# A change to a kernel

A Trainium2 kernel in Tile. Each change is traced through the code before it is run; then its result is given, and at the end why.

## The inputs

From the reference program:

~~~python
D_MODEL = 1024
BATCH = 1
SEQ = 256
DEPTH = 1
GRID_W = 64
CTX_LEN = 256
MLA_HEADS = 8
MLA_NOPE = 64
MLA_ROPE = 32
MLA_QK = MLA_NOPE + MLA_ROPE
MLA_V = 64
Q_LORA = 384
KV_LORA = 256
NA_HEADS = 8
NA_DIM = 64
NA_WIN_H = 8
NA_WIN_W = 16
MIX_WIDTH = MLA_HEADS * MLA_V + NA_HEADS * NA_DIM
Q_COLS = Q_LORA + NA_HEADS * NA_DIM
KV_COLS = KV_LORA + MLA_ROPE + 2 * NA_HEADS * NA_DIM
N_GROUPS = 4
EXPERTS_PER_GROUP = 4
N_EXPERTS = N_GROUPS * EXPERTS_PER_GROUP
TOP_K_IN_GROUP = 2
D_EXPERT = 512
Q_BLOCK = 128
ROPE_THETA = 10000.0
NORM_EPS = 1e-6
MASK_VALUE = -1e30
CHUNK = 64
MEM_LEN = 256
CONV_DIM = D_MODEL
CONV_WIDTH = 3
SB_HEADS = 16
SB_HEAD_DIM = 64
SB_DIM = SB_HEADS * SB_HEAD_DIM
SB_BLOCK = 128
X_HEADS = 4
X_HEAD_DIM = 256
X_DIM = X_HEADS * X_HEAD_DIM
N_BRANCH = 3
D_FF = 4 * D_MODEL
EPS = 1e-6
IN_SPLITS = [CONV_DIM, CONV_DIM, CONV_DIM, SB_DIM, SB_DIM, SB_DIM, X_DIM, N_BRANCH * D_MODEL]
IN_COLS = int(sum(IN_SPLITS))
_drawn_inputs = setup_inputs
def setup_inputs(seed=0):
    out = dict(first_inputs(seed))
    for name, value in second_inputs(seed + 1).items():
        if name != "x":
            out[name + "_2"] = value
    return out
def setup_inputs(seed=0):
    import zlib
    import numpy as np
    out = dict(_drawn_inputs(seed))
    spreads = {}
    factors = {'norm_attn_g': 8.0,
     'norm_ffn_g': 4.568,
     'q_a_norm_g': 8.0,
     'kv_a_norm_g': 8.0,
     'na_rel_bias': 4.199,
     'b_router_group': 7.813,
     'b_router_expert': 8.0,
     'g_mix_2': 2.999,
     'g_mem_2': 8.0,
     'q_norm_g_2': 8.0,
     'k_norm_g_2': 8.0,
     'g_mlp_2': 13.015}
    for name, (base, spread) in spreads.items():
        noise = np.random.default_rng([zlib.crc32(name.encode()), seed]).standard_normal(out[name].shape)
        drawn = base * np.exp(spread * noise) if base else spread * noise
        out[name] = __import__('jax').numpy.asarray(drawn.astype(out[name].dtype))
    for name, factor in factors.items():
        out[name] = (out[name] * factor).astype(out[name].dtype)
    return out
~~~

## The kernel

This version passes the check below. Parts that the changes do not touch are left out, as marked.

~~~python
from collections import deque
from contextlib import ExitStack
import numpy as np
import concourse.bass as bass
import concourse.tile as tile
from concourse import mybir
F32 = mybir.dt.float32
F32R = mybir.dt.float32r
BF = mybir.dt.bfloat16
I32 = mybir.dt.int32
AF = mybir.ActivationFunctionType
OP = mybir.AluOpType
AX = mybir.AxisListType
# ... lines 14 to 27 left out
C_ID, C_U, C_COS, C_SIN, C_NAM, C_IOTA, C_LT = 0, 128, 256, 288, 320, 384, 448
NC_ = 464
def host_consts():
# ... lines 31 to 35 left out
    for t in range(2):
        pos = p + 128 * t
# ... lines 38 to 48 left out
def prep(inp):
    f = {k: np.asarray(v) for k, v in inp.items()}
    a = {}
    a["consts"] = host_consts()
    a["pk"] = np.zeros((128, 128), np.float32)
    a["pk"][:NPK] = np.concatenate([f[n].reshape(r, 128) for n, r in _PK])
    f4 = f["norm_ffn_g"].reshape(2, 128, 4).transpose(0, 2, 1)
    a["pk"][PKC["norm_ffn_g"][0]:PKC["norm_ffn_g"][0] + 8] = f4.reshape(8, 128)
    rb = f["na_rel_bias"][0]
    pad = np.zeros((8, 15, 128), rb.dtype)
    pad[:, :, 48:79] = rb[:, :, ::-1]
    a["relpad"] = pad
    a["wr"] = np.ascontiguousarray(np.concatenate([f["w_router_group"][0], f["w_router_expert"][0]], axis=1))
    a["br"] = np.ascontiguousarray(np.concatenate([f["b_router_group"], f["b_router_expert"]], axis=1))
    a["bmod"] = np.ascontiguousarray(f["b_mod"].reshape(12, 512)[[0, 6, 4, 1, 7, 5, 2, 8, 10, 3, 9, 11]].reshape(4, 3, 512))
    a["fng"] = np.ascontiguousarray(f["final_norm_g"].reshape(1, 1024))
    a["x"], a["ctx"], a["mem"] = f["x"][0], f["ctx"][0], f["mem_2"][0]
    for n in ["w_mod", "w_in", "w_uq", "w_ukv", "w_out", "w_gate", "w_up", "w_down", "w_in_2", "w_conv_out_2",
              "w_sb_out_2", "w_mem_kv_2", "w_x_out_2", "w_out_2", "w_up_2", "w_down_2"]:
        a[n] = f[n][0]
    return {k: np.ascontiguousarray(v) for k, v in a.items()}
class Job:
    def __init__(self, pieces, n, lhs=None, evac=None, acc=None, start=True, stop=True, rhs=None, width=256):
        self.pieces, self.n, self.lhs, self.evac, self.acc = pieces, n, lhs, evac, acc
        self.start, self.stop, self.rhs, self.width = start, stop, rhs, width
def body(tc, d, out, dbg=None, stop=None):
    nc = tc.nc
    V, A, G, T = nc.vector, nc.scalar, nc.gpsimd, nc.tensor
    es = ExitStack()
    cp = es.enter_context(tc.tile_pool(name="cst", bufs=1))
    sp = es.enter_context(tc.tile_pool(name="slots", bufs=1))
    pp = es.enter_context(tc.tile_pool(name="ps", bufs=4, space=bass.MemoryType.PSUM))
    dp = es.enter_context(tc.tile_pool(name="dram", bufs=1, space=bass.MemoryType.DRAM))
# ... lines 82 to 85 left out
    def take(shape, dt=F32, name="t"):
        assert free, ("no slot for", name, [o[1].name if hasattr(o[1], "name") else o[2] for o in owner.values()])
        i = free.popleft()
        uid[0] += 1
        t = sp.tile(shape, dt, name=f"{name}_{uid[0]}", tag=f"s{i}")
        owner[id(t)] = (i, t, name)
        return t
    def give(*ts):
        for t in ts:
            free.append(owner.pop(id(t))[0])
    def bank(tag="b"):
        uid[0] += 1
        return pp.tile([128, 512], F32, name=f"{tag}_{uid[0]}", tag=tag)
# ... lines 99 to 101 left out
    def pump():
        while plan and len(loaded) < lim[0] and len(free) > lim[1]:
            load_next()
    def keep(n):
        lim[:] = [99, n]
        pump()
    def load_next():
        key, shape, src = plan.popleft()
        t = take(shape, F32, "raw")
        loaded[key] = t
# ... lines 112 to 115 left out
    def raw(key):
        while key not in loaded:
            assert plan, key
            load_next()
        return loaded[key]
    def raw_done(key):
        give(loaded.pop(key))
# ... lines 123 to 128 left out
    def plan_w(key, w, K, c0, n, r0=0):
# ... lines 130 to 132 left out
        while k < nk:
            m = min(4, nk - k)
            kk = (key, k)
            plan.append((kk, [128, m, n], kpn(w[r0 + k * 128:r0 + (k + m) * 128, c0:c0 + n])))
            ps.append((kk, m))
            k += m
        return ps
    la = [2]
    flip = [0]
    class Stream:
        def __init__(self):
            self.g = []
            self.prepared = {}
            self.pos = 0
            self.nprep = 0
            self.hold = None
        def add(self, job):
            k = 0
            tot = sum(m for _, m in job.pieces)
            for key, m in job.pieces:
                a = 0
                while a < m:
                    kg = min(2, m - a)
                    self.g.append((job, key, a, k, kg, k == 0, k + kg == tot, a + kg == m))
                    a += kg
                    k += kg
            job.end = len(self.g)
        def prep(self, i):
            job, key, a, k, kg, first, last, done = self.g[i]
            r = raw(key)
            s = take([128, 2, kg, job.n], F32R, "split")
            src = r[:, a:a + kg, :]
            flip[0] += 1
            if flip[0] % 4 == 0:
                V.tensor_copy(s[:, 0], src)
            else:
                A.activation(s[:, 0], src, AF.Copy)
            V.tensor_tensor(s[:, 1], src, s[:, 0].bitcast(F32), op=OP.subtract)
            if done:
                raw_done(key)
                pump()
            self.prepared[i] = s
        def step(self):
            i = self.pos
            end = len(self.g) if self.hold is None else self.hold
            while self.nprep <= min(i + la[0], end - 1):
                self.prep(self.nprep)
                self.nprep += 1
            job, key, a, k, kg, first, last, done = self.g[i]
            s = self.prepared.pop(i)
            if job.rhs is not None:
                self.step_w(job, s, k, kg, first, last)
                give(s)
                pump()
                self.pos += 1
                return
            if first:
                job.accs = job.acc() if job.acc else [bank("acc")[:, :job.n] for _ in job.lhs]
            for m, (hi, lo) in enumerate(job.lhs):
                for kk in range(kg):
                    for j, (x, w) in enumerate(((hi, 0), (lo, 0), (hi, 1))):
                        T.matmul(job.accs[m], x(k + kk), s[:, w, kk, :],
                                 start=job.start and first and kk == 0 and j == 0,
                                 stop=job.stop and last and kk == kg - 1 and j == 2)
                if last and job.evac:
                    job.evac(m, job.accs[m])
# ... lines 199 to 204 stand in the diff
            if first:
                job.accs = job.acc() if job.acc else [bank("acc") for _ in range(nb // per)]
            for b in range(nb):
                bk = job.accs[b // per]
                for hi, lo in job.rhs:
                    o = wd * (b % per)
                    for kk in range(kg):
                        for j, (x, w) in enumerate(((hi, 0), (lo, 0), (hi, 1))):
                            T.matmul(bk[:, o:o + wd], s[:, w, kk, 128 * b:128 * b + 128], x(k + kk),
                                     start=first and b % per == 0 and kk == 0 and j == 0,
                                     stop=last and kk == kg - 1 and j == 2, skip_group_check=True)
                if last and (b + 1) % per == 0:
                    job.evac(b // per, bk)
        def ahead(self, n):
            while self.nprep < min(self.pos + n, len(self.g)):
                self.prep(self.nprep)
                self.nprep += 1
        def run(self, job=None):
            end = job.end if job else len(self.g)
            while self.pos < end:
                self.step()
        def gen(self, job=None):
            end = job.end if job else len(self.g)
            while self.pos < end:
                self.step()
                yield
    S = Stream()
    def lhs_of(hi, lo, toks):
        return [((lambda k, t=t: hi[:, k, t:t + 128]), (lambda k, t=t: lo[:, k, t:t + 128])) for t in toks]
    def interleave(main, *others):
        acc = [0.0] * len(others)
        live = [True] * len(others)
        for _ in main:
            for i, (g, r) in enumerate(others):
                acc[i] += r
                while live[i] and acc[i] >= 1:
                    acc[i] -= 1
                    live[i] = next(g, StopIteration) is not StopIteration
        for i, (g, r) in enumerate(others):
            if live[i]:
                for _ in g:
                    pass
    def interleave_n(main, side, r):
        acc = 0.0
        for _ in main:
            acc += r
            while acc >= 1:
                acc -= 1
                next(side)
    def pipeline(n, stages, lags):
        mx = max(lags)
        for t in range(n + mx):
# ... lines 257 to 259 left out
            yield
    ndbg = [0]
    def dump(name, ap):
        if dbg is not None and name in dbg:
            nc.sync.dma_start(dbg[name], ap)
    cst = cp.tile([128, NC_], F32, name="cst")
    pkr = cp.tile([128, 128], F32, name="pkr")
# ... lines 267 to 269 left out
    nc.sync.dma_start(cst, d["consts"])
    nc.sync.dma_start(pkr, d["pk"])
    ident = cst[:, C_ID:C_ID + 128]
    Um = cst[:, C_U:C_U + 128]
    A.preload_act_table_set("natural_log_exp_and_others")
    br = cp.tile([128, 20], F32, name="br")
    wr = cp.tile([128, 8, 20], F32, name="wr")
# ... lines 277 to 285 left out
    def ld_x(t):
        nc.sync.dma_start(t, d["x"].rearrange("(t p) d -> p t d", p=128))
        nc.sync.dma_start(br, bass.AP(tensor=d["br"].tensor, offset=d["br"].offset, ap=[[0, 128], [1, 20]]))
# ... lines 289 to 293 left out
    def ld_bm(t):
        G.memset(t, 0.0)
# ... lines 296 to 320 left out
    def ld_bias(hh):
        def f(t):
            for r in range(2):
                for h in range(4):
# ... lines 325 to 327 left out
                    G.dma_start(t[64 * r:64 * r + 64, h], src)
# ... lines 329 to 362 left out
    xnd = dp.tile([128, 2, 1024], F32, name="xnd")
# ... lines 364 to 383 left out
    pump()
    ones = cp.tile([128, 128], F32, name="ones")
    V.memset(ones, 1.0)
    junk = [cp.tile([128, 1024], BF, name="junkA", tag="junk")]
    cols = cp.tile([128, NPK], F32, name="cols")
    b = bank()
    T.transpose(b[:, 0:128], pkr, ident)
    V.tensor_copy(cols, b[:, 0:NPK])
    def col(name, i=0, n=None):
        o, r = PKC[name]
        n = r - i if n is None else n
        return cols[:, o + i:o + i + n]
    negL = cp.tile([128, 128], F32R, name="negL")
    V.tensor_scalar(negL, Um, -1.0, None, op0=OP.add)
    onesr = cp.tile([128, 128], F32R, name="onesr")
    V.tensor_scalar(onesr, Um, 0.0, 1.0, op0=OP.mult, op1=OP.add)
    negO = cp.tile([128, 128], F32R, name="negO")
    V.tensor_scalar(negO, Um, 0.0, -1.0, op0=OP.mult, op1=OP.add)
    identb = cp.tile([128, 128], BF, name="identb")
    V.tensor_copy(identb, ident)
    Umb = cp.tile([128, 128], BF, name="Umb")
    V.tensor_copy(Umb, Um)
    onesb = cp.tile([128, 128], BF, name="onesb")
    V.memset(onesb, 1.0)
    maskb = cp.tile([128, 128], BF, name="maskb")
    V.tensor_scalar(maskb, negL.bitcast(F32), 1e30, None, op0=OP.mult)
    def smal(shape, name, dt=F32, bufs=1):
# ... lines 411 to 419 stand in the diff
            for i, c in enumerate(bias):
                h = slice(n // 2 * i, n // 2 * i + n // 2)
                V.tensor_scalar(v[:, h], ss[:, h], 1.0 / D, c, op0=OP.mult, op1=OP.add)
        A.activation(t, v, AF.Ln)
        A.activation(r, t, AF.Exp, scale=-0.5)
        if between:
            between()
        V.tensor_tensor(t, r, r, op=OP.mult)
        V.tensor_tensor(t, t, v, op=OP.mult)
        V.tensor_scalar(t, t, -0.5, 1.5, op0=OP.mult, op1=OP.add)
        V.tensor_tensor(r, r, t, op=OP.mult)
        return r
    def sumsq(acc, src):
        A.activation(junk[0][:, :src.shape[-1]], src, AF.Square, accum_out=acc)
    def trans_bank(srcs, tag="b"):
        bk = bank(tag)
        for i, s in enumerate(srcs):
            p, m = s.shape[0], s.shape[1]
            T.transpose(bk[0:m, i * 128:i * 128 + p], s, ident)
        return bk
    def transposed_pairs(src, nk):
        for kp in range(nk // 2):
            bk = trans_bank([src(tt, 2 * kp + kk) for kk in range(2) for tt in range(2)])
            yield 2 * kp, bk.rearrange("p (k t) -> p k t", k=2)
    def hilo(hi, lo, src, gain=None):
        if gain is None:
            A.activation(hi, src, AF.Copy)
            V.tensor_tensor(lo, src, hi.bitcast(F32), op=OP.subtract)
        else:
            A.activation(hi, src, AF.Copy if isinstance(gain, float) else AF.Identity, scale=gain)
            V.scalar_tensor_tensor(lo, src, gain, hi.bitcast(F32), op0=OP.mult, op1=OP.subtract)
    ssm = smal([128, 2], "ssm")
    def mem_T(src, hi, lo):
        for k0 in range(0, 8, 4):
            bks = [bank(), bank()]
            for kk in (0, 2):
                for k in (kk, kk + 1):
                    for tt in range(2):
                        o = 256 * (k // 2) + 128 * tt
                        T.transpose(bks[k % 2][:, o:o + 128], src[:, tt, (k0 + k) * 128:(k0 + k + 1) * 128], ident)
                for k in (kk, kk + 1):
                    bk = bks[k % 2][:, 256 * (k // 2):256 * (k // 2) + 256]
                    hilo(hi[:, k0 + k], lo[:, k0 + k], bk, col("g_mem_2", k0 + k, 1))
                yield
    memTh, memTl = take([128, 8, 256], F32R, "memTh"), take([128, 8, 256], F32R, "memTl")
    rmem = smal([128, 2], "rmem")
    ktmp = take([128, 2, 1024], F32, "ktmp")
    mkT = take([128, 8, 256], F32, "mkT")
    ssk = [smal([128, 2, 2], f"ssk{c}") for c in range(2)]
    def ev_memk(c):
        def f(m, ps):
            A.activation(ktmp[:, m, 512 * c:512 * c + 512], ps, AF.Identity, scale=rmem[:, m:m + 1])
# ... lines 472 to 474 left out
            if m == 1:
                r = rstd_of(ssk[c].rearrange("p a b -> p (a b)"), 256, f"rk{c}")
# ... lines 477 to 482 left out
    def memk_T(c):
        for k0, bk in transposed_pairs(lambda tt, k: ktmp[:, tt, 512 * c + k * 128:512 * c + k * 128 + 128], 4):
            for kk in range(2):
                A.activation(mkT[:, 4 * c + k0 + kk], bk[:, kk], AF.Identity, scale=col("k_norm_g_2", kk, 1))
    mlhs = lhs_of(memTh, memTl, (0, 128))
    mvt = {0: take([128, 2, 512], F32, "mvt")}
    def ev_memv(c):
        def f(m, ps):
            A.activation(mvt[c][:, m, :], ps, AF.Identity, scale=rmem[:, m:m + 1])
# ... lines 492 to 496 left out
    S.hold = len(S.g)
    la[0] = 1
    for i, _ in enumerate(mem_T(mem, memTh, memTl)):
        if i == 0:
            S.ahead(1)
        else:
            S.step()
    la[0] = 2
    for tt in range(2):
        sumsq(ssm[:, tt:tt + 1], mem[:, tt, :])
    give(mem)
    V.tensor_copy(rmem, rstd_of(ssm, 1024, "rmem0"))
    S.step()
    e16 = smal([128, 16], "e16")
    cc = cols[:, 0:16]
    A.activation(e16, cc, AF.Exp, scale=-1.0)
    V.tensor_scalar(e16, e16, 1.0, None, op0=OP.add)
    V.reciprocal(e16, e16)
    V.tensor_tensor(e16, e16, cc, op=OP.mult)
# ... lines 516 to 564 left out
    for tt in range(2):
# ... lines 566 to 568 left out
    la[0] = 1
    S.step()
    la[0] = 0
    for _ in mr:
# ... lines 573 to 583 left out
    la[0] = 1
# ... lines 585 to 591 left out
    def mod_T():
        for kp in range(4):
            for r, nm, src in ((1, "c", ctxt), (0, "x", xn)):
# ... lines 595 to 601 left out
                hi, lo = [h_of(w, 2 * kp, 256 if nm == "x" else 0, 256, 2) for w in range(2)]
# ... lines 603 to 659 left out
    J_wo = []
    rt = cp.tile([128, 4, 64], F32, name="rt", tag="rt")
    def rope(x1, x2, h, V=V):
# ... lines 663 to 665 left out
        for tt in range(2):
# ... lines 667 to 674 left out
    S.hold = J_nv.end
    for i, _ in enumerate(mod_T()):
# ... lines 677 to 681 left out
    la[0] = 2
# ... lines 683 to 703 left out
    bias = [raw("bias0"), raw("bias1")]
# ... lines 705 to 709 left out
    S.hold = J_ukv[1].end
# ... lines 711 to 720 left out
    a2 = smal([128, 8], "a2")
# ... lines 722 to 726 left out
    def router_const():
        b = bank("acc")
        for k in range(8):
            T.matmul(b[:, 0:20], sh2[:, k:k + 1].to_broadcast([128, 128]), wr[:, k, :], start=(k == 0), stop=(k == 7),
                     skip_group_check=True)
        V.tensor_tensor(br, br, b[:, 0:20], op=OP.add)
# ... lines 733 to 771 left out
    oTh = take([128, 8, 256], F32R, "oTh")
    oTl = take([128, 8, 256], F32R, "oTl")
# ... lines 774 to 778 left out
    def at_s0(i):
        p, j, tt = units[i]
        if p >= 4:
            if j:
                return
            abk[i], abk[i + 1] = bank(), bank()
            for jj in range(2):
                r = slice(64 * jj, 64 * jj + 64)
                T.matmul(abk[i + jj], nqT[r, p - 4, tt * 128:(tt + 1) * 128], nkT[r, p - 4, :], start=True, stop=True)
        else:
            b = abk[i] = bank("acc" if j else "b")
            T.matmul(b, st["qT"][0:96, 2 * p + j, tt * 128:(tt + 1) * 128], kT[p // 2][0:96, (2 * p + j) % 4, :],
                     start=True, stop=True)
    def at_s1(i):
        p, j, tt = units[i]
        b = abk[i]
        if p >= 4:
            bt = bias[(p - 4) // 2][:, 2 * (p % 2) + j, 2 - 2 * tt:6 - 2 * tt, ::-1]
            lv = b[:, 256:512].rearrange("p (e n) -> p e n", e=4)
            V.tensor_tensor(lv, lv, bt, op=OP.add)
        s = sm[:, i % 4]
        V.tensor_reduce(s[:, 0:1], b, AX.X, OP.max, negate=True)
        A.activation(P4[:, i % 4], b, AF.Exp, bias=s[:, 0:1], accum_out=s[:, 1:2])
# ... lines 802 to 807 left out
        p, j, tt = units[i]
# ... lines 809 to 811 left out
    def at_s3(i):
        p, j, tt = units[i]
        if j == 0 or tt == 0:
            return
        b = bank("acc")
        for m in range(4):
            for jj in range(2):
                vv = st["nv"][:, m, (2 * (p - 4) + jj) * 64:(2 * (p - 4) + jj) * 64 + 64] if p >= 4 else \
                    st["v"][:, m, (2 * p + jj) * 64:(2 * p + jj) * 64 + 64]
                T.matmul(b[64 * jj:64 * jj + 64, 0:256], vv, PT[p % 2][:, jj, m, :],
                         start=(m == 0), stop=(m == 3), skip_group_check=True)
        hilo(oTh[:, p], oTl[:, p], b[:, 0:256])
        if p == 7:
            give(nqT, nkT, st["nv"])
# ... lines 826 to 828 left out
            pump()
    gb = {}
    bcb = {}
    def bcast_mm(i, g):
        p = 32 * (2 * i + g)
        acc = bcb[i, g] = bank("b" if i else "acc")
        T.matmul(acc, ones[p:p + 1, :], grow[p:p + 1, :], start=True, stop=True)
    def bcast_rows(i, t):
        for g in range(2):
            bcast_mm(i, g)
            A.activation(t[:, g], bcb[i, g], AF.Copy)
    ss2 = smal([128, 2, 2], "ss2")
    def ev_wo(c):
        def f(m, ps):
            s = slice(512 * c, 512 * c + 512)
            V.tensor_tensor(gb[0][:, 2 + m], ps, gb[0][:, c], op=OP.mult)
            V.tensor_tensor(x[:, m, s], x[:, m, s], gb[0][:, 2 + m], op=OP.add)
            sumsq(ss2[:, m, c:c + 1], x[:, m, s])
        return f
    wol = [((lambda k, t=t: oTh[:, (k + 4) % 8, t:t + 128]), (lambda k, t=t: oTl[:, (k + 4) % 8, t:t + 128]))
           for t in (0, 128)]
    J_wo = [Job(P_wo[c], 512, wol, ev_wo(c)) for c in range(2)]
    for j in J_wo:
        S.add(j)
    side = latents()
    n = 0
    for i, _ in enumerate(pipeline(32, [at_s0, at_s1, at_s1b, at_s2, at_s3], [0, 0, 1, 3, 5])):
        if i < 15:
            while n < 1.6 * (i + 1) and side:
                n += 1
                if next(side, StopIteration) is StopIteration:
                    side = None
        elif side:
            for _ in side:
                pass
            side = None
            lim[:] = [99, 3]
        if i == 31:
            S.hold = len(S.g)
            S.ahead(2)
        if i in (33, 34):
            S.step()
    dump("oTh", oTh.bitcast(F32))
    give(st["qT"], *kT, st["v"], P4, *PT)
    lim[:] = [99, 5]
    gb[0] = take([128, 4, 512], F32, "gb")
# ... lines 875 to 881 stand in the diff
        for tt in range(2):
            for k in range(4):
                o = 256 * (k % 2) + 128 * tt
                T.transpose(bks[k // 2][:, o:o + 128], x[:, tt, 512 * c + k:512 * c + 512:4], ident)
        return bks
    def xa_evac(c, bks):
        for k in range(4):
            bk = bks[k // 2][:, 256 * (k % 2):256 * (k % 2) + 256]
            if k < 2:
                V.tensor_scalar(xaT[:, 4 * c + k], bk, a2[:, 4 * c + k:4 * c + k + 1], None, op0=OP.mult)
            else:
                A.activation(xaT[:, 4 * c + k], bk, AF.Identity, scale=a2[:, 4 * c + k:4 * c + k + 1])
    lgb = bank("acc")
    def logits(c, *tts):
        for tt in tts:
            for k in range(4 * c, 4 * c + 4):
                T.matmul(lgb[:, 20 * tt:20 * tt + 20], xaT[:, k, tt * 128:(tt + 1) * 128], wr[:, k, :],
# ... lines 899 to 908 stand in the diff
    def add_x(k, first=False):
        if first:
            yT[k] = bank("acc")
# ... lines 912 to 982 stand in the diff
        D[n] = cp.tile([128, 2, 4, 64], F32R, name=f"D{n}", tag="junk")
        V.tensor_tensor(D[n], iot.to_broadcast([128, 2, 4, 64]), posm[:, :, 4 * n:4 * n + 4, None].to_broadcast([128, 2, 4, 64]),
                        op=OP.is_equal)
    slots_of(0)
    x_lo(xh, xlo, 0, 1)
    t16 = smal([128, 2, 16], "t16")
    ge_ = smal([128, 2, 4], "ge")
    c1 = [smal([128, 2], f"c1_{i}") for i in range(4)]
    V.tensor_scalar(t16, selm, -1.0, -NEG, op0=OP.add, op1=OP.mult)
    V.tensor_reduce(c1[0], lg[:, :, 0:4], AX.X, OP.max)
    V.tensor_tensor(t16, t16, lg[:, :, 4:20], op=OP.add)
    V.tensor_tensor(ge_, lg[:, :, 0:4], c1[0][:, :, None].to_broadcast([128, 2, 4]), op=OP.subtract)
    V.tensor_reduce(c1[1], t16, AX.X, OP.max)
    V.tensor_tensor(t16, t16, c1[1][:, :, None].to_broadcast([128, 2, 16]), op=OP.subtract)
    A.activation(ge_, ge_, AF.Exp)
    A.activation(t16, t16, AF.Exp)
    A.preload_act_table_set("silu_and_others")
    xg = {}
    xh_ = {0: (xh, xlo)}
    def gather(n):
        xh, xlo = xh_[n]
        Dn = [D[n][:, tt].rearrange("p e c -> p (e c)") for tt in range(2)]
        def part(q, bks, i):
            h, tt = (xh, xh, xlo, xlo)[i], i % 2
            for k in range(4):
                T.matmul(bks[k // 2][:, 256 * (k % 2):256 * (k % 2) + 256],
                         h[:, tt, (4 * q + k) * 128:(4 * q + k + 1) * 128], Dn[tt],
                         start=(i == 0 and k % 2 == 0), stop=(i == 3), skip_group_check=True)
        def evac(q, bks):
            for k in range(4 * q, 4 * q + 4):
                bk = bks[(k % 4) // 2][:, 256 * (k % 2):256 * (k % 2) + 256]
                if k in (0, 1, 4, 6):
                    V.tensor_scalar(xg[n][:, k], bk, a2[:, k:k + 1], sh2[:, k:k + 1], op0=OP.mult, op1=OP.add)
                else:
# ... lines 1017 to 1023 stand in the diff
                part(q, bq[q], 3)
                evac(q, bq[q])
            return
        for q in range(2):
            bks = [bank(), bank()]
            for i in range(4):
                part(q, bks, i)
            evac(q, bks)
            yield
    xg[0] = take([128, 8, 256], F32, "xg")
    for _ in gather(0):
        pass
    give(xh, xlo)
    bl = bank()
    T.matmul(bl[:, 0:32], onesb, selc, start=True, stop=True, skip_group_check=True)
    comb = smal([128, 2, 16], "comb")
    V.tensor_reduce(c1[2], ge_, AX.X, OP.add)
    V.tensor_reduce(c1[3], t16, AX.X, OP.add)
    V.tensor_tensor(c1[2], c1[2], c1[3], op=OP.mult)
    V.reciprocal(c1[2], c1[2])
    V.tensor_tensor(comb, t16, c1[2][:, :, None].to_broadcast([128, 2, 16]), op=OP.mult)
    cw3 = smal([128, 2, 16, 3], "cw3", BF)
    crest = smal([128, 2, 16], "crest")
    for i in range(3):
        V.tensor_copy(cw3[:, :, :, i], crest if i else comb)
        if i < 2:
            V.tensor_tensor(crest, crest if i else comb, cw3[:, :, :, i], op=OP.subtract)
    dump("comb", comb)
    fgm = smal([128, 8], "fgm")
    V.tensor_tensor(fgm, col("final_norm_g"), col("g_mix_2"), op=OP.mult)
    cover = smal([128, 2, 16], "cover")
    V.scalar_tensor_tensor(cover, posm, CAP - 1000.0, comb, op0=OP.is_ge, op1=OP.mult)
    tot = smal([128, 16], "tot")
    V.tensor_reduce(tot, bl[:, 0:32].rearrange("p (t e) -> p e t", t=2), AX.X, OP.add)
    V.tensor_reduce(cm, tot, AX.X, OP.max)
    V.tensor_scalar(cm, cm, CAP + 0.5, None, op0=OP.is_gt)
    over = smal([1, 1], "over", I32)
    V.tensor_copy(over, cm[0:1])
    DT = None
    wc = cp.tile([128, 2, 2], F32, name="wc")
    def pair_map():
        return RA[:, 2, 0:192].bitcast(BF).rearrange("p (t e c) -> p t e c", t=2, e=3)
    def map_pair(p):
        Dp = pair_map()
        V.tensor_tensor(Dp[:, :, 0:2], iot.to_broadcast([128, 2, 2, 64]),
                        posm[:, :, 2 * p:2 * p + 2, None].to_broadcast([128, 2, 2, 64]), op=OP.is_equal)
        V.tensor_copy(Dp[:, :, 2], Dp[:, :, 0])
    def slot_weights(p):
        bk = bank()
        Dp = pair_map()
        for s in range(2):
            for tt in range(2):
                T.matmul(bk[:, 6 * s:6 * s + 6], Dp[:, tt, s:s + 2].rearrange("p e c -> p (e c)"),
                         cw3[:, tt, 2 * p:2 * p + 2, :].rearrange("p e i -> p (e i)"),
                         start=(s == 0 and tt == 0), stop=(s == 1 and tt == 1), skip_group_check=True)
        V.tensor_reduce(wc.rearrange("p s e -> p (s e)"), bk[:, 0:12].rearrange("p (s i) -> p s i", i=3), AX.X, OP.add)
    def build_DT(p):
        bk = bank()
        Dp = pair_map()
        for s in range(2):
            for tt in range(2):
                T.matmul(bk[:, (2 * s + tt) * 128:(2 * s + tt + 1) * 128],
                         Dp[:, tt, s:s + 2].rearrange("p e c -> p (e c)"), identb,
                         start=(s == 0 and tt == 0), stop=(s == 1 and tt == 1), skip_group_check=True)
        A.activation(DT, bk, AF.Copy)
    lim[:] = [99, 0]
    pump()
    gu = {}
    def moe_up(e, k0, k1):
        if k0 == 0:
            gu[e] = bank()
        b = gu[e]
        for k in range(k0, k1):
            lt = xg[e // 4][:, k, (e % 4) * 64:(e % 4) * 64 + 64]
            for j, nm in enumerate("ug" if e % 2 else "gu"):
                T.matmul(b[64 * j:64 * j + 64, :], lt, raw((nm, e, k // 4))[:, k % 4, :],
                         start=(k == 0), stop=(k == 7), skip_group_check=True)
            if k % 4 == 3:
                for nm in "gu":
                    raw_done((nm, e, k // 4))
                pump()
    def pair_tiles(p):
        return (gm[:, 2, :], gm[:, 3, :]) if p else (RA[:, 1, :], RA[:, 0, :])
    def moe_act(e):
        b = gu.pop(e)
        sl, hd = pair_tiles(e // 2)
        lo, hi = (slice(64, 128), slice(0, 64)) if e % 2 else (slice(0, 64), slice(64, 128))
        A.activation(sl[lo], b[lo, :], AF.Silu)
        V.tensor_tensor(hd[hi], b[hi, :], sl[lo], op=OP.mult)
    def hT_pair():
        return RA[:, 3, :].rearrange("p (k c) -> p k c", k=4)
    def moe_hT(p):
        hd = pair_tiles(p)[1]
        bk = bank()
        for k in range(4):
            T.transpose(bk[:, 128 * k:128 * k + 128], hd[:, 256 * (k // 2) + k % 2:256 * (k // 2) + 256:2], ident)
        V.tensor_copy(RA[:, 3, :], bk)
    def moe_down(e, evac=True):
        b = bank()
        t = hT_pair()[:, :, 0:64] if e % 2 else hT_pair()[:, :, 64:128]
        for k in range(4):
            for j in range(2):
                dh = j ^ (e % 2)
                T.matmul(b[64 * j:64 * j + 64, :], t[:, k, :], raw(("d", e, k // 2))[:, k % 2, 512 * dh:512 * dh + 512],
                         start=(k == 0), stop=(k == 3), skip_group_check=True)
            if k % 2:
                raw_done(("d", e, k // 2))
        pump()
        if evac:
            moe_out(e, b)
        return b
    def moe_out(e, b):
# ... lines 1136 to 1138 left out
        for r, dh in pd:
            V.scalar_tensor_tensor(RA[r, dh, :], b[r, :], wc[r, dh, e % 2:e % 2 + 1], gm[r, dh], op0=OP.mult, op1=OP.mult)
# ... lines 1141 to 1143 left out
    def moe_comb(p):
        for dh in range(2):
            for w in range(2):
                for i in range(4):
                    k = 4 * dh + i
                    T.matmul(y_of(k), RB[:, w, dh, 128 * i:128 * i + 128], DT[:, 256 * dh:256 * dh + 256],
                             start=False, stop=(p == 7 and w == 1), skip_group_check=True)
# ... lines 1151 to 1154 left out
    def ev_sqk(i, c):
        def f(b, ps):
            V.tensor_tensor(s2["qk"[i]][:, 4 * c + 2 * b:4 * c + 2 * b + 2], ps.rearrange("p (a t) -> p a t", a=2),
                            s2["rb"][:, i:i + 1, :].to_broadcast([128, 2, 256]), op=OP.mult)
        return f
    def ev_sv(c):
        def f(m, ps):
            A.activation(svt[:, m, 512 * c:512 * c + 512], ps, AF.Identity, scale=r12[:, m:m + 1])
        return f
    def ev_xq(c):
        def f(m, ps):
            A.activation(xqs[:, m, 512 * c:512 * c + 512], ps, AF.Identity, scale=r12[:, m:m + 1])
# ... lines 1167 to 1169 left out
    def ev_ch(c):
        def f(b, ps):
            V.tensor_tensor(s2["u"][:, 2 * b:2 * b + 2], ps.rearrange("p (a t) -> p a t", a=2),
                            s2["rb"][:, 2:3, :].to_broadcast([128, 2, 256]), op=OP.mult)
# ... lines 1174 to 1186 left out
    def conv(k):
# ... lines 1188 to 1190 left out
        A.activation(y, u, AF.Identity, scale=wj[2])
        V.scalar_tensor_tensor(y[:, 1:256], u[:, 0:255], wj[1], y[:, 1:256], op0=OP.mult, op1=OP.add)
        V.scalar_tensor_tensor(y[:, 2:256], u[:, 0:254], wj[0], y[:, 2:256], op0=OP.mult, op1=OP.add)
    gates = [None] * 3
    def ev_g(i, c):
        def f(m, ps):
            A.activation(gates[i][:, m, 512 * c:512 * c + 512], ps, AF.Sigmoid, scale=r12[:, m:m + 1])
        return f
    J2 = {}
    for nm, c in O_in2:
        if nm in ("sq", "sk"):
            J2[nm, c] = Job(P_in2[nm, c], 512, evac=ev_sqk(nm == "sk", c), rhs=urhs,
                            acc=(lambda: [bank(), bank()]) if (nm, c) == ("sq", 0) else None)
        elif nm in ("ch", "cc", "cb"):
            J2[nm, c] = Job(P_in2[nm, c], 512, evac={"ch": ev_ch, "cc": ev_cc, "cb": ev_cb}[nm](c), rhs=urhs)
        else:
            J2[nm, c] = Job(P_in2[nm, c], 512, ulhs, ev_g(int(nm[1]), c) if nm[0] == "g" else {"sv": ev_sv, "xq": ev_xq}[nm](c))
        S.add(J2[nm, c])
    i = S.pos
    S.g[i:i + 8] = [S.g[i + j] for j in (0, 1, 2, 4, 5, 3, 6, 7)]
    S.hold = S.pos
    def beyond():
        flag = nc.values_load(over[0:1, 0:1], min_val=0, max_val=1)
        with tc.If(flag > 0, label="over"):
            hbb = take([128, 2048], F32, "hb")
            hb = hbb[:, 0:1024].rearrange("p (t n) -> p t n", t=2)
            hbT = hbb[:, 1024:2048].rearrange("p (k t) -> p k t", k=4)
# ... lines 1218 to 1224 stand in the diff
                    k = k0 + kk
                    V.tensor_scalar(h2T[:, k], bk[:, kk], a2[:, k:k + 1], sh2[:, k:k + 1], op0=OP.mult, op1=OP.add)
            give(xb)
            for e in range(NE):
                wt = {}
                for nm, w in (("g", d["w_gate"]), ("u", d["w_up"])):
                    for kh in range(2):
                        wt[nm, kh] = take([128, 4, 512], F32, "fb")
                        G.dma_start(flat(wt[nm, kh]), runs(w[e][512 * kh:512 * kh + 512, :], 4))
                for tt in range(2):
                    bg, bu = bank(), bank()
                    for nm, b in (("g", bg), ("u", bu)):
                        for k in range(8):
                            T.matmul(b, h2T[:, k, tt * 128:(tt + 1) * 128], wt[nm, k // 4][:, k % 4, :],
                                     start=(k == 0), stop=(k == 7))
                    A.activation(hb[:, tt], bg, AF.Silu)
                    V.scalar_tensor_tensor(hb[:, tt], bu, cover[:, tt, e:e + 1], hb[:, tt], op0=OP.mult, op1=OP.mult)
                for t in wt.values():
                    give(t)
                wd = [take([128, 4, 512], F32, "fb") for _ in range(2)]
                for dh in range(2):
                    G.dma_start(wd[dh], kpn(d["w_down"][e][:, 512 * dh:512 * dh + 512]))
                    G.tensor_tensor(wd[dh], wd[dh], gm[:, dh:dh + 1].to_broadcast([128, 4, 512]), op=OP.mult)
                for k0, bk in transposed_pairs(lambda tt, k: hb[:, tt, k * 128:(k + 1) * 128], 4):
                    A.activation(hbT[:, k0:k0 + 2], bk, AF.Copy)
                for dh in range(2):
                    for i in range(4):
                        for k in range(4):
                            T.matmul(y_of(4 * dh + i), wd[dh][:, k, 128 * i:128 * i + 128], hbT[:, k, :], start=False,
                                     stop=False, skip_group_check=True)
                give(*wd)
            give(hbb, h2T)
        A.preload_act_table_set("silu_and_others")
    for e in range(NE):
# ... lines 1259 to 1269 left out
        if e % 2 == 0:
            if e and e % 4 == 0:
                g = gather(e // 4)
                next(g)
                moe_hT(p - 1)
                next(g)
                give(*xh_[e // 4])
                pump()
# ... lines 1278 to 1281 left out
            else:
# ... lines 1283 to 1286 left out
                else:
                    RA = take([128, 4, 512], F32, "RA")
                    lim[:] = [99, 0]
                    pump()
# ... lines 1291 to 1294 left out
        else:
            moe_up(e, 0, 4)
            if e == 1:
                RB = take([128, 2, 2, 512], F32R, "RB")
                lim[:] = [99, 0]
                pump()
                DT = cp.tile([128, 512], F32R, name="DT", tag="DT")
# ... lines 1302 to 1305 left out
            if e % 4 == 3 and e < 12:
                x_lo(*hl, 0)
                x_hi(hl[0], 1)
# ... lines 1309 to 1314 left out
        if e % 4 == 3:
            give(xg.pop(e // 4))
            if e < 12:
                xg[e // 4 + 1] = take([128, 8, 256], F32, "xg")
            pump()
# ... lines 1320 to 1327 left out
        if e == 12:
            junk[0] = cp.tile([128, 1024], BF, name="junkB", tag="junk")
# ... lines 1330 to 1338 left out
    S.hold = None
# ... lines 1340 to 1364 left out
        for tt in range(2):
# ... lines 1366 to 1370 left out
    la[0] = 2
# ... lines 1372 to 1382 left out
    for tt in range(2):
# ... lines 1384 to 1392 left out
    rb = s2["rb"] = take([128, 3, 256], F32, "rb")
# ... lines 1394 to 1398 left out
    for tt in range(2):
# ... lines 1400 to 1545 left out
    S.hold = None
# ... lines 1547 to 1607 left out
    def ev_up(j):
        def f(i, ps):
# ... lines 1610 to 1613 left out
            hi, lo = [hidT[j][:, w, 2 * i:2 * i + 2, :].rearrange("p a t -> p (a t)") for w in range(2)]
# ... lines 1615 to 1650 left out
    for tt in range(2):
# ... lines 1652 to 1654 left out
    V.tensor_tensor(r5[0], r5_, r5_, op=OP.mult)
# ... lines 1656 to 1679 left out
~~~

## The check

Each version is built for the chip and then run in the instruction-level simulator with its race detector on. The run must end, and the outputs must be finite and agree with the reference within bounds. A version can fail by a data race, a semaphore race, a deadlock, NaN or inf, wrong values, a read of memory that it has not written, or a refusal by the build. The simulator fills memory that was never written with NaN and refuses most reads of bytes that still belong to an earlier tile. Tile gives a tile its slot at its first write; tiles of one tag take their slots in the order in which the code first writes them, while other ready work may be reordered; a deadlock over slots is found when the kernel is built. The race detector takes semaphore waits and drains, with what follows from them, as order. Queue order serves between TensorE's matmuls and transposes, except in the row-tile case below; on another engine it does not order a compute instruction's write after an earlier compute instruction's read, whatever the distance. It also counts as data races, when nothing orders them, two engines on one PSUM bank and 32-partition quadrant, reads included; two matmuls from different row tiles of one tiling mode into one bank and quadrant; and two Pool instructions in which different Q7 cores both read or both write the same 16 partitions, the cores being counted from each operand's start partition. A wait on an engine's compute instruction covers its earlier compute instructions. Most reads of SBUF or PSUM bytes last written under another tensor's name are refused, padding included.

## Change 1, to the kernel above

~~~diff
--- before.py
+++ after.py
@@ -199,6 +199,27 @@
             give(s)
             pump()
             self.pos += 1
+        def by_tile(self, job):
+            i0 = self.pos
+            job.accs = [bank("acc")[:, :job.n] for _ in job.lhs]
+            for m, (hi, lo) in enumerate(job.lhs):
+                for i in range(i0, job.end):
+                    _, key, a, k, kg, first, last, done = self.g[i]
+                    while self.nprep < min(i + la[0] + 1, job.end):
+                        self.prep(self.nprep)
+                        self.nprep += 1
+                    s = self.prepared[i]
+                    for kk in range(kg):
+                        for j, (x, w) in enumerate(((hi, 0), (lo, 0), (hi, 1))):
+                            T.matmul(job.accs[m], x(k + kk), s[:, w, kk, :], start=first and kk == 0 and j == 0,
+                                     stop=last and kk == kg - 1 and j == 2)
+                    if last:
+                        job.evac(m, job.accs[m])
+                    yield m, i - i0
+            for i in range(i0, job.end):
+                give(self.prepared.pop(i))
+            self.pos = job.end
+            pump()
         def step_w(self, job, s, k, kg, first, last):
             nb, wd = job.n // 128, job.width
             per = 512 // wd
@@ -411,9 +432,10 @@
         return cp.tile(shape, dt, name=name, tag=name, bufs=bufs)
     def rstd_of(ss, D, name, bias=None, between=None):
         n = ss.shape[-1]
-        v = smal([128, n], name + "_v")
+        tmp = name if bias is not None or between is None else "rb"
+        v = smal([128, n], tmp + "_v")
         r = smal([128, n], name + "_r")
-        t = smal([128, n], name + "_t")
+        t = smal([128, n], tmp + "_t")
         if bias is None:
             V.tensor_scalar(v, ss, 1.0 / D, EPS, op0=OP.mult, op1=OP.add)
         else:
@@ -875,7 +897,9 @@
     bcast_rows(0, gb[0])
     S.hold = len(S.g)
     S.run(J_wo[0])
-    S.step()
+    bt = S.by_tile(J_wo[1])
+    next(bt)
+    next(bt)
     xaT = take([128, 8, 256], F32, "xaT")
     def xa_T(c):
         bks = [bank() for _ in range(2)]
@@ -899,10 +923,11 @@
                          start=(k == 0 and tt == 0), stop=(k == 7), skip_group_check=True)
     G.dma_start(xnd[:, :, 0:512], x[:, :, 0:512])
     xa_evac(0, xa_T(0))
-    S.step()
+    next(bt)
     keep(2)
     logits(0, 0, 1)
     lim[:] = [99, 5]
+    router_const()
     yT = [None] * 4
     def y_of(k):
         return yT[k % 4][:, 256 * (k // 4):256 * (k // 4) + 256]
@@ -912,71 +937,93 @@
         for tt in range(2):
             T.matmul(y_of(k)[:, tt * 128:(tt + 1) * 128], x[:, tt, k * 128:(k + 1) * 128], ident,
                      start=first and tt == 0, stop=False, skip_group_check=True)
-    la[0] = 4
-    S.run(J_wo[1])
-    la[0] = 2
-    router_const()
-    give(oTh, oTl, gb[0])
-    dump("x2", x)
-    G.dma_start(xnd[:, :, 512:1024], x[:, :, 512:1024])
-    keep(4)
-    xb = xa_T(1)
-    ss2t = smal([128, 2], "ss2t")
-    V.tensor_tensor(ss2t, ss2[:, :, 0], ss2[:, :, 1], op=OP.add)
-    r2 = rstd_of(ss2t, 1024, "r2", between=lambda: xa_evac(1, xb))
-    add_x(0, True)
-    add_x(1, True)
-    logits(1, 0, 1)
-    give(xaT)
-    keep(4)
-    gm = take([128, 4, 512], F32, "gm")
-    xh = take([128, 2, 1024], F32R, "xh")
-    xlo = take([128, 2, 1024], F32R, "xlo")
-    keep(1)
     def fo(t):
         return t.rearrange("p (h j q) -> p h j q", h=2, j=4)
     def fi(t):
         return t.rearrange("p (h q j) -> p h j q", h=2, j=4)
+    r2 = [None, None]
     def x_hi(hi, *tts):
         for tt in tts:
-            A.activation(fo(hi[:, tt]), fi(x[:, tt, :]), AF.Identity, scale=r2[:, tt:tt + 1])
+            A.activation(fo(hi[:, tt]), fi(x[:, tt, :]), AF.Identity, scale=r2[tt])
     def x_lo(hi, lo, *tts):
         for tt in tts:
             for h in range(2):
-                V.scalar_tensor_tensor(fo(lo[:, tt])[:, h], fi(x[:, tt, :])[:, h], r2[:, tt:tt + 1],
+                V.scalar_tensor_tensor(fo(lo[:, tt])[:, h], fi(x[:, tt, :])[:, h], r2[tt],
                                        fo(hi[:, tt].bitcast(F32))[:, h], op0=OP.mult, op1=OP.subtract)
-    x_hi(xh, 0)
     lg = smal([128, 2, 20], "lg")
-    for tt in range(2):
-        V.scalar_tensor_tensor(lg[:, tt], lgb[:, 20 * tt:20 * tt + 20], r2[:, tt:tt + 1], br, op0=OP.mult, op1=OP.add)
-    dump("lg", lg)
-    add_x(2, True)
-    add_x(3, True)
-    bcast_rows(1, gm)
-    x_hi(xh, 1)
     rank = smal([128, 2, 5, 4], "rank")
-    lq = lg.rearrange("p t (g e) -> p (t g) e", g=5)
-    others, own = lq[:, :, None, :].to_broadcast([128, 10, 4, 4]), lq[:, :, :, None].to_broadcast([128, 10, 4, 4])
-    cmp = cp.tile([128, 320], F32, name="cmp", tag="junk")
-    gt, ge = [cmp[:, 160 * i:160 * i + 160].rearrange("p (g i j) -> p g i j", g=10, i=4) for i in range(2)]
-    V.tensor_tensor(ge, others, own, op=OP.is_ge)
-    V.tensor_tensor(gt, others, own, op=OP.is_gt)
-    V.tensor_tensor(ge, ge, cst[:, C_LT:C_LT + 16].rearrange("p (i j) -> p i j", i=4)[:, None].to_broadcast([128, 10, 4, 4]),
-                    op=OP.mult)
-    V.tensor_tensor(gt, gt, ge, op=OP.max)
-    V.tensor_reduce(rank.rearrange("p t g e -> p (t g) e"), gt, AX.X, OP.add)
     goh = smal([128, 2, 4], "goh")
     selm = smal([128, 2, 16], "selm", BF)
-    V.tensor_scalar(goh, rank[:, :, 0], 0.0, None, op0=OP.is_equal)
-    V.scalar_tensor_tensor(selm.rearrange("p t (g e) -> p t g e", g=4), rank[:, :, 1:5], 1.5,
-                           goh[:, :, :, None].to_broadcast([128, 2, 4, 4]), op0=OP.is_lt, op1=OP.mult)
-    bl = bank()
     selc = selm.rearrange("p t e -> p (t e)")
-    T.matmul(bl[:, 0:32], Umb, selc, start=True, stop=False, skip_group_check=True)
-    T.matmul(bl[:, 16:32], onesb, selm[:, 0], start=False, stop=True, skip_group_check=True)
     posm = smal([128, 2, 16], "posm")
     cm = smal([128, 1], "cm")
-    V.scalar_tensor_tensor(posm, selm, -1000.0, bl[:, 0:32].rearrange("p (t e) -> p t e", t=2), op0=OP.mult, op1=OP.add)
+    cmp = rt.rearrange("p a b -> p (a b)")
+    def root(tt):
+        bks = [bank() for _ in range(2)]
+        for k in range(4):
+            T.transpose(bks[k // 2][:, 128 * (k % 2):128 * (k % 2) + 128], x[:, tt, 512 + k:1024:4], ident)
+        t = smal([128, 1], "ss2t")
+        V.tensor_tensor(t, ss2[:, tt, 0:1], ss2[:, tt, 1:2], op=OP.add)
+        def evac():
+            for k in range(4):
+                o, i = xaT[:, 4 + k, tt * 128:(tt + 1) * 128], bks[k // 2][:, 128 * (k % 2):128 * (k % 2) + 128]
+                if k < 2:
+                    V.tensor_scalar(o, i, a2[:, 4 + k:5 + k], None, op0=OP.mult)
+                else:
+                    A.activation(o, i, AF.Identity, scale=a2[:, 4 + k:5 + k])
+        r2[tt] = rstd_of(t, 1024, f"r2{tt}", between=evac)
+    def select(tt):
+        V.scalar_tensor_tensor(lg[:, tt], lgb[:, 20 * tt:20 * tt + 20], r2[tt], br, op0=OP.mult, op1=OP.add)
+        lq = lg[:, tt].rearrange("p (g e) -> p g e", g=5)
+        others, own = lq[:, :, None, :].to_broadcast([128, 5, 4, 4]), lq[:, :, :, None].to_broadcast([128, 5, 4, 4])
+        gt, ge = [cmp[:, 80 * i:80 * i + 80].rearrange("p (g i j) -> p g i j", g=5, i=4)
+                  for i in range(2)]
+        V.tensor_tensor(ge, others, own, op=OP.is_ge)
+        V.tensor_tensor(gt, others, own, op=OP.is_gt)
+        V.tensor_tensor(ge, ge, cst[:, C_LT:C_LT + 16].rearrange("p (i j) -> p i j", i=4)[:, None].to_broadcast([128, 5, 4, 4]),
+                        op=OP.mult)
+        V.tensor_tensor(gt, gt, ge, op=OP.max)
+        V.tensor_reduce(rank[:, tt], gt, AX.X, OP.add)
+        V.tensor_scalar(goh[:, tt], rank[:, tt, 0], 0.0, None, op0=OP.is_equal)
+        V.scalar_tensor_tensor(selm[:, tt].rearrange("p (g e) -> p g e", g=4), rank[:, tt, 1:5], 1.5,
+                               goh[:, tt, :, None].to_broadcast([128, 4, 4]), op0=OP.is_lt, op1=OP.mult)
+    def position(tt):
+        bl = bank()
+        T.matmul(bl[:, 0:16], Umb, selm[:, tt], start=True, stop=(tt == 0), skip_group_check=True)
+        if tt:
+            T.matmul(bl[:, 0:16], onesb, selm[:, 0], start=False, stop=True, skip_group_check=True)
+        V.scalar_tensor_tensor(posm[:, tt], selm[:, tt], -1000.0, bl[:, 0:16], op0=OP.mult, op1=OP.add)
+    next(bt)
+    for m, i in bt:
+        if (m, i) == (1, 0):
+            root(0)
+        if (m, i) == (1, 1):
+            logits(1, 0)
+        if (m, i) == (1, 2):
+            select(0)
+            position(0)
+    la[0] = 2
+    give(oTh, oTl, gb[0])
+    dump("x2", x)
+    G.dma_start(xnd[:, :, 512:1024], x[:, :, 512:1024])
+    keep(3)
+    add_x(0, True)
+    root(1)
+    xh = take([128, 2, 1024], F32R, "xh")
+    xlo = take([128, 2, 1024], F32R, "xlo")
+    x_hi(xh, 0)
+    add_x(1, True)
+    logits(1, 1)
+    give(xaT)
+    gm = take([128, 4, 512], F32, "gm")
+    keep(1)
+    select(1)
+    x_hi(xh, 1)
+    add_x(2, True)
+    bcast_rows(1, gm)
+    dump("lg", lg)
+    position(1)
+    add_x(3, True)
     iot = cst[:, C_IOTA:C_IOTA + 64][:, None, None, :]
     D = {}
     def slots_of(n):
@@ -1017,7 +1064,7 @@
                     A.activation(xg[n][:, k], bk, AF.Identity, scale=a2[:, k:k + 1], bias=sh2[:, k:k + 1])
         if n == 0:
             bq = [[bank(), bank()] for _ in range(2)]
-            for i in range(3):
+            for i in (0, 1, 2):
                 for q in range(2):
                     part(q, bq[q], i)
             for q in range(2):
@@ -1218,7 +1265,7 @@
             xb = take([128, 2, 1024], F32, "xb")
             G.dma_start(xb, xnd)
             for tt in range(2):
-                V.tensor_scalar(xb[:, tt], xb[:, tt], r2[:, tt:tt + 1], None, op0=OP.mult)
+                V.tensor_scalar(xb[:, tt], xb[:, tt], r2[tt], None, op0=OP.mult)
             h2T = take([128, 8, 256], F32, "h2b")
             for k0, bk in transposed_pairs(lambda tt, k: xb[:, tt, 512 * (k // 4) + k % 4:512 * (k // 4) + 512:4], 8):
                 for kk in range(2):
~~~

### Trace

1. The hunks, in diff order.
 - `by_tile`: a generator that runs one job tile by tile. It uses two "acc" banks and holds every split tile to the end.
 - `rstd_of`: scratch tags become `rb_v`/`rb_t` when `between` is given without `bias`.
 - `S.step()` becomes `bt = S.by_tile(J_wo[1])` with two `next`. A third replaces the later step, and `router_const()` moves up.
 - The router block is split per token tile into `root`, `select` and `position`. `r2` becomes a list of two [128,1] tiles, `cmp` moves from tag "junk" to `rt`, and the takes and `keep` calls are reordered.
 - `range(3)` becomes `(0, 1, 2)`, which is the same.
 - `beyond` uses `r2[tt]`.

2. Generator count. `J_wo[1]` has K=1024, hence two pieces of 4 and four groups; say i = 4..7. The yields are (0,0)..(0,3), (1,0)..(1,3). Two `next`, one after `xa_evac(0, ...)`, and one before the loop consume m=0. The loop then sees (1,0)..(1,3) and runs on to `give(self.prepared.pop(i))`. The fourth `next` resumes at i=7, where `last` holds, so `job.evac(0, ...)` is emitted before `root(0)`. `root(0)` reads `x[:, 0, 512+k:1024:4]` and `ss2[:, 0, 0:2]`, and both are written by then.

3. Preparation. Two steps ran inside the attention loop, then `S.run(J_wo[0])` with `la[0]` 2 left `nprep` at 6 and `pos` at 4. At i=4 the bound is min(7,8), so group 6 is prepared. At i=5 group 7 is prepared and its raw is released. For m=1 all four are in `prepared`. Afterwards `pos` = `nprep` = 8, and no stale split stays.

4. Do four held splits exhaust the slots? With `lim[1]` 5 and raws still planned, about 5 are free after `J_wo[0]`. Prep 6 leaves 4. Prep 7 takes one and returns one raw, leaving 4. `xaT` leaves 3, and `keep(2)` loads one, leaving 2. No take falls in m=1. The end gives 4 (6), and the pump goes to 5. `give(oTh, oTl, gb[0])` makes 8, and `keep(3)` leaves 3. `xh` and `xlo` leave 1, `give(xaT)` makes 2, `gm` leaves 1, and `xg` leaves 0. The old order also ended at 0. The slot total itself is in left-out lines.

5. Matmul flags in `by_tile`. `start` is true only for group 4, kk=0, j=0, and `stop` only for group 7, kk=1, j=2, once per m. Each m has its own bank. Transposes, logits and `router_const` between them write other banks, so no `has_written` bits are cleared under an open sum.

6. "acc" banks, 4 slots. First writes now come in the order accs[0], `lgb`, the router bank, accs[1] (at m=1), `yT[0]`, `yT[1]`, `yT[2]`, `yT[3]`. Can `yT[1]` be made to wait for `lgb`? Strict rotation would put it there, with `logits(1, 1)` behind it in code order. Tile allocates from a pool of free slots, however. accs[0] is free after its evacuation, the router bank after `V.tensor_tensor(br, br, ...)`, and accs[1] after evac(1). Those three serve `yT[0..2]`. `yT[3]` needs `lgb`, whose last read is in `select(1)`, and `add_x(3, True)` stands after it.

7. "b" banks, 4 slots. `xa_T(0)` uses 2, `root(0)` 2, `position(0)` 1, `root(1)` 2, `bcast_rows(1, gm)` 2 and `position(1)` 1. Each is read soon after, before the fourth successor is needed. In `root`, bank 0 is read only by VectorE (k 0,1) and bank 1 only by ScalarE (k 2,3), so no two readers share a bank.

8. `lgb` is read in part: `select(0)` reads columns 0:20, then `logits(1, 1)` writes 20:40 of the same bank. The Trainium skill's PSUM page makes two engines on one bank and quadrant a collision. Both accesses are on the same tile `lgb`, and Tile serializes same-bank pairs of two engines within a tensor. The only `start` is k=0, tt=0 in `logits(0, 0, 1)`. Tile 0's later sums and the later tile 1 sums therefore add as intended.

9. `router_const` earlier: it reads `sh2` and `wr`, and updates `br` before either `select`. The code crossed over is the rest of `J_wo[1]`, which writes `x`, `gb` and `ss2`, not these. The producer of `sh2` stands in left-out lines, before the old and the new call both.

10. Shapes in `select`. `lg[:, tt]` is [128,20], viewed as [128,5,4]. The compares are [128,5,4,4], 80 columns each, inside the 256 of `rt`. The reduce gives [128,5,4] = `rank[:, tt]`. `goh` is [128,4], and `selm[:, tt]` is viewed as [128,4,4]. Tie handling through `C_LT` is the same per group.

11. `position`. For tt=0 it is U·sel0. For tt=1 it is U·sel1 plus ones·sel0, as the old columns 16:32 were. `start`/`stop` are right. `posm[:, tt]` takes one PSUM input. `selc` is still defined for the later count.

12. `rt` as scratch: would a later tile of tag "rt", written before `select(0)`, break it? None is printed. Nothing printed shows the slot moved on, so no fault can be founded here. `cmp` leaving "junk" lets `D[0]` follow `junkA` directly. The last `sumsq` of `junkA` is in `ev_wo(1)`, before `slots_of(0)`.

13. `rb_v`/`rb_t`, one buffer each: root(0)'s `v` and `t` are last read inside `rstd_of`, before root(1)'s first write. The `r` tiles have tags `r20_r` and `r21_r`, never rewritten in printed code, so `x_hi`, `x_lo` and `beyond` read live values. The `between` callback only evacuates. `ss2t` is rewritten only after its read. `s2["rb"]` lives under a slot tag.

14. `scale=r2[tt]` hands a whole [128,1] tile where a slice stood before. Whole tiles are given to instructions throughout, and a [P,1] float32 operand is legal as scale and scalar. A type check on scalars is not visible.

15. `logits(1, 0)` reads `xaT[:, 4:8, 0:128]`, written by `root(0)`'s `evac`. `logits(1, 1)` reads 128:256 after `root(1)`. `give(xaT)` follows, and `gm` pops a slot that was already free. Both halves are written before their reads.

16. Weighing: no printed line gives a fault. The riskiest access is the write of `lgb` by `logits(1, 1)` after the partial read in `select(0)`, closed by the same-tensor bank tracking. Next come the new "acc" order, closed by the free pool, and then the hidden uses of tag "rt". A pass is expected; if it fails, a slot deadlock is the likeliest form.

Verdict before the run: it passes the check (chance of passing: 80 in 100).

### Result

The version passed the check.

## Why change 1 passed

A near version read memory that it had not written, or went out of bounds:

~~~text
RuntimeError: Attempt to read data for psum tensor acc_312_2371 (id: 158) accessed memory that's potentially conflicting with
  - acc_301_2295 (line 98, 
~~~

From that version to this one:

~~~diff
--- before.py
+++ after.py
@@ -202,11 +202,11 @@
         def by_tile(self, job):
             i0 = self.pos
-            while self.nprep < job.end:
-                self.prep(self.nprep)
-                self.nprep += 1
             job.accs = [bank("acc")[:, :job.n] for _ in job.lhs]
             for m, (hi, lo) in enumerate(job.lhs):
                 for i in range(i0, job.end):
                     _, key, a, k, kg, first, last, done = self.g[i]
+                    while self.nprep < min(i + la[0] + 1, job.end):
+                        self.prep(self.nprep)
+                        self.nprep += 1
                     s = self.prepared[i]
                     for kk in range(kg):
@@ -898,5 +898,7 @@
     S.hold = len(S.g)
     S.run(J_wo[0])
-    S.step()
+    bt = S.by_tile(J_wo[1])
+    next(bt)
+    next(bt)
     xaT = take([128, 8, 256], F32, "xaT")
     def xa_T(c):
@@ -922,5 +924,5 @@
     G.dma_start(xnd[:, :, 0:512], x[:, :, 0:512])
     xa_evac(0, xa_T(0))
-    S.step()
+    next(bt)
     keep(2)
     logits(0, 0, 1)
@@ -992,5 +994,6 @@
             T.matmul(bl[:, 0:16], onesb, selm[:, 0], start=False, stop=True, skip_group_check=True)
         V.scalar_tensor_tensor(posm[:, tt], selm[:, tt], -1000.0, bl[:, 0:16], op0=OP.mult, op1=OP.add)
-    for m, i in S.by_tile(J_wo[1]):
+    next(bt)
+    for m, i in bt:
         if (m, i) == (1, 0):
             root(0)
~~~

The easiest place to break is the sum of `J_wo[1]`, because `by_tile` draws its own banks: `job.accs = [bank("acc")[:, :job.n] for _ in job.lhs]`. Its matmuls start a sum only with `start=first and kk == 0 and j == 0`, and `first` is true for the job's first group alone. A sum is whole only if that group also goes through `by_tile`. `bt = S.by_tile(J_wo[1])`, followed by every `next(bt)` and `for m, i in bt`, secures this. All four groups of each token tile go into the one bank drawn for it.

The near version ran the first two groups with `S.step()`, whose banks took the start, and only then called `S.by_tile(J_wo[1])`. There `i0` was the third group, so no matmul into the new banks had `start`, and they accumulated onto bytes of an earlier "acc" tile. The message names `acc_312_2371` against `acc_301_2295`. The former is likely a `by_tile` bank; the text is cut. The rule comes from the check, which refuses most reads of bytes that still belong to an earlier tile. By the PSUM page, a matmul without `first_mm` adds where the bit is set and overwrites where it is clear. The first two groups' products lie in the banks that `S.step()` drew, and no printed line brings them into the new ones; they would be in the sum only if a new bank happened to get the same slot with its bits still set.

On a chip. No chip run of this version is shown, and a pass in the simulator leaves that open.

The trace in hindsight. The forecast was right. Step 5 decided it: "`start` is true only for group 4", once per `m`, each in its own bank. Steps 2 and 3 supply the count that makes this enough: positions 4 to 7 all run inside the generator, with four `next` calls for the first tile and the loop for the second. The trace did not name the split job as the danger and called the write of `lgb` the riskiest access. Step 4 starts from an estimated five free slots, step 9 rests on a left-out producer of `sh2`, and step 12 on left-out uses of `rt`. The pass settles these, and step 6's reliance on the free pool for `yT[1]`.

To carry over. When a job's matmul loop moves to a routine that draws its own PSUM banks, check that the group carrying `start` runs in that routine too, and that no earlier group has already gone to other banks.
